# Layer-0 post-norm residual update: last two feature tiles moved from the Vector engine to GpSimd, with the gate pre-applied on the Scalar engine

A Trainium2 kernel in raw Bass, reviewed for correctness before it was run.

## The reference

~~~python
import jax, jax.numpy as jnp
from jax import lax
import numpy as np
D_MODEL = 1024
BATCH = 1
SEQ = 256
DEPTH = 2
GRID_W = 64
CTX_LEN = 256
HEAD_DIM = 64
BRANCH_W = 512
N_BRANCH = 3
A_HEADS = 8
A_KV_HEADS = 2
A_GROUP = A_HEADS // A_KV_HEADS
WINDOW = 128
A_KV_W = A_KV_HEADS * HEAD_DIM
CONV_K = 3
NA_HEADS = 8
NA_ROWS_MAX = 8
NA_COLS = 16
ROPE_BASE = 10000.0
IN_SIZES = (BRANCH_W, A_KV_W, A_KV_W, BRANCH_W, BRANCH_W, BRANCH_W, BRANCH_W, BRANCH_W, BRANCH_W, N_BRANCH * D_MODEL)
IN_COLS = sum(IN_SIZES)
FFN_DENSE = 2816
N_EXPERTS = 8
TOP_K = 2
FFN_EXPERT = 3584
MOE_BLOCK = 128
N_DENSE = (DEPTH + 1) // 2
N_MOE = DEPTH // 2
RMS_EPS = 1e-6
kernel_name = "hybrid_gated_window_conv_natten_moe_dit"
def rmsnorm(x, g):
    xf = x.astype(jnp.float32)
    y = xf * lax.rsqrt(jnp.mean(xf * xf, axis=-1, keepdims=True) + RMS_EPS)
    return (y * g.astype(jnp.float32)).astype(x.dtype)
def modulate(h, shift, scale):
    return h * (1 + scale) + shift
def split_cols(z):
    parts, off = [], 0
    for n in IN_SIZES:
        parts.append(z[..., off:off + n])
        off += n
    return parts
def to_heads(t, n_heads):
    return t.reshape(t.shape[0], t.shape[1], n_heads, HEAD_DIM)
def axial_rope_tables(n_tokens, dtype):
    pos = jnp.arange(n_tokens)
    row = (pos // GRID_W).astype(jnp.float32)
    col = (pos % GRID_W).astype(jnp.float32)
    half = HEAD_DIM // 2
    inv = 1.0 / (ROPE_BASE ** (jnp.arange(0, half, 2, dtype=jnp.float32) / half))
    ar = row[:, None] * inv[None]
    ac = col[:, None] * inv[None]
    ang = jnp.concatenate([ar, ar, ac, ac], axis=-1)[:, None, :]
    return jnp.cos(ang).astype(dtype), jnp.sin(ang).astype(dtype)
def axial_rope(t, cos, sin):
    half, quarter = HEAD_DIM // 2, HEAD_DIM // 4
    def rot(u):
        return jnp.concatenate([-u[..., quarter:], u[..., :quarter]], axis=-1)
    rotated = jnp.concatenate([rot(t[..., :half]), rot(t[..., half:])], axis=-1)
    return t * cos + rotated * sin
def joint_softmax(parts, sink=None):
    m = parts[0].max(axis=-1, keepdims=True)
    for s in parts[1:]:
        m = jnp.maximum(m, s.max(axis=-1, keepdims=True))
    if sink is not None:
        m = jnp.maximum(m, sink)
    es = [jnp.exp(s - m) for s in parts]
    den = es[0].sum(axis=-1, keepdims=True)
    for e in es[1:]:
        den = den + e.sum(axis=-1, keepdims=True)
    if sink is not None:
        den = den + jnp.exp(sink - m)
    return [e / den for e in es]
def window_gqa(q, k, v, kc, vc, sink):
    b, s = q.shape[:2]
    nb = s // WINDOW
    scale = HEAD_DIM ** -0.5
    qb = q.reshape(b, nb, WINDOW, A_KV_HEADS, A_GROUP, HEAD_DIM)
    def band(t):
        tp = jnp.pad(t.reshape(b, nb, WINDOW, A_KV_HEADS, HEAD_DIM), ((0, 0), (1, 1), (0, 0), (0, 0), (0, 0)))
        return jnp.concatenate([tp[:, :-2], tp[:, 1:-1], tp[:, 2:]], axis=2)
    kb, vb = band(k), band(v)
    qpos = jnp.arange(s).reshape(nb, WINDOW)
    kpos = (jnp.arange(nb)[:, None] - 1) * WINDOW + jnp.arange(3 * WINDOW)[None]
    valid = ((jnp.abs(qpos[:, :, None] - kpos[:, None, :]) <= WINDOW)
             & (kpos[:, None, :] >= 0) & (kpos[:, None, :] < s))
    s_win = jnp.einsum('bnqkgd,bnjkd->bnkgqj', qb, kb, preferred_element_type=jnp.float32) * scale
    s_win = jnp.where(valid[None, :, None, None], s_win, -jnp.inf)
    s_ctx = jnp.einsum('bnqkgd,bjkd->bnkgqj', qb, kc, preferred_element_type=jnp.float32) * scale
    sk = sink.astype(jnp.float32).reshape(A_KV_HEADS, A_GROUP)[:, :, None, None]
    p_win, p_ctx = joint_softmax([s_win, s_ctx], sk)
    o = (jnp.einsum('bnkgqj,bnjkd->bnqkgd', p_win.astype(vb.dtype), vb)
         + jnp.einsum('bnkgqj,bjkd->bnqkgd', p_ctx.astype(vc.dtype), vc))
    return o.reshape(b, s, A_HEADS * HEAD_DIM)
def context_gqa(q, k, v, sink):
    b, n = q.shape[:2]
    qg = q.reshape(b, n, A_KV_HEADS, A_GROUP, HEAD_DIM)
    s = jnp.einsum('blkgd,bjkd->bkglj', qg, k, preferred_element_type=jnp.float32) * HEAD_DIM ** -0.5
    sk = sink.astype(jnp.float32).reshape(A_KV_HEADS, A_GROUP)[:, :, None, None]
    (p,) = joint_softmax([s], sk)
    o = jnp.einsum('bkglj,bjkd->blkgd', p.astype(v.dtype), v)
    return o.reshape(b, n, A_HEADS * HEAD_DIM)
def short_conv(x_in, gate_b, gate_c, w):
    u = gate_c * x_in
    v = lax.conv_general_dilated(u, w[:, None, :].astype(u.dtype), window_strides=(1,),
                                 padding=((CONV_K // 2, CONV_K // 2),),
                                 dimension_numbers=('NWC', 'WIO', 'NWC'),
                                 feature_group_count=u.shape[-1])
    return gate_b * v
def neighbourhood_attn(q, k, v, kc, vc, rpb):
    b, s = q.shape[:2]
    rows = s // GRID_W
    kr = min(NA_ROWS_MAX, rows)
    kcn = NA_COLS
    scale = HEAD_DIM ** -0.5
    qg = q.reshape(b, rows, GRID_W, NA_HEADS, HEAD_DIM)
    kg = k.reshape(b, rows, GRID_W, NA_HEADS, HEAD_DIM)
    vg = v.reshape(b, rows, GRID_W, NA_HEADS, HEAD_DIM)
    r = jnp.arange(rows)
    row_idx = jnp.clip(r - kr // 2, 0, rows - kr)[:, None] + jnp.arange(kr)[None]
    k_rows = kg[:, row_idx]
    v_rows = vg[:, row_idx]
    col = jnp.arange(GRID_W)
    col_start = jnp.clip(col - kcn // 2, 0, GRID_W - kcn)
    col_ok = (col[None, :] >= col_start[:, None]) & (col[None, :] < col_start[:, None] + kcn)
    dr = row_idx - r[:, None] + NA_ROWS_MAX - 1
    dc = jnp.clip(col[None, :] - col[:, None], -(kcn - 1), kcn - 1) + kcn - 1
    bias = rpb.astype(jnp.float32)[:, dr[:, None, :, None], dc[None, :, None, :]]
    bias = jnp.where(col_ok[None, None, :, None, :], bias, -jnp.inf).transpose(1, 0, 2, 3, 4)
    s_nb = jnp.einsum('brqhd,brkjhd->brhqkj', qg, k_rows, preferred_element_type=jnp.float32) * scale + bias[None]
    s_nb = s_nb.reshape(b, rows, NA_HEADS, GRID_W, kr * GRID_W)
    s_ctx = jnp.einsum('brqhd,bjhd->brhqj', qg, kc, preferred_element_type=jnp.float32) * scale
    p_nb, p_ctx = joint_softmax([s_nb, s_ctx])
    p_nb = p_nb.reshape(b, rows, NA_HEADS, GRID_W, kr, GRID_W)
    o = (jnp.einsum('brhqkj,brkjhd->brqhd', p_nb.astype(v_rows.dtype), v_rows)
         + jnp.einsum('brhqj,bjhd->brqhd', p_ctx.astype(vc.dtype), vc))
    return o.reshape(b, s, NA_HEADS * HEAD_DIM)
def context_mha(q, k, v):
    s = jnp.einsum('blhd,bjhd->bhlj', q, k, preferred_element_type=jnp.float32) * HEAD_DIM ** -0.5
    (p,) = joint_softmax([s])
    o = jnp.einsum('bhlj,bjhd->blhd', p.astype(v.dtype), v)
    return o.reshape(q.shape[0], q.shape[1], NA_HEADS * HEAD_DIM)
def branch_merge(o_a, o_b, o_c, gate_pre, b_gate, w_branch, w_out):
    o = jnp.stack([o_a, o_b, o_c], axis=-2)
    proj = jnp.einsum('bnrc,rcd->bnrd', o, w_branch)
    g = jax.nn.sigmoid(gate_pre.reshape(*gate_pre.shape[:-1], N_BRANCH, D_MODEL) + b_gate.reshape(N_BRANCH, D_MODEL))
    return jnp.sum(g * proj, axis=-2) @ w_out
def mixer_sublayer(hx, hc, cos, sin, w_in, b_gate, sink, conv_w, rpb, w_branch, w_out, with_ctx_out):
    qa, ka, va, ux, gbx, gcx, qn, kn, vn, gx = split_cols(hx @ w_in)
    qa_c, ka_c, va_c, uc, gbc, gcc, qn_c, kn_c, vn_c, gc = split_cols(hc @ w_in)
    ka_c, va_c = to_heads(ka_c, A_KV_HEADS), to_heads(va_c, A_KV_HEADS)
    kn_c, vn_c = to_heads(kn_c, NA_HEADS), to_heads(vn_c, NA_HEADS)
    o_a = window_gqa(axial_rope(to_heads(qa, A_HEADS), cos, sin), axial_rope(to_heads(ka, A_KV_HEADS), cos, sin),
                     to_heads(va, A_KV_HEADS), ka_c, va_c, sink)
    o_b = short_conv(ux, gbx, gcx, conv_w)
    o_c = neighbourhood_attn(to_heads(qn, NA_HEADS), to_heads(kn, NA_HEADS), to_heads(vn, NA_HEADS), kn_c, vn_c, rpb)
    y_x = branch_merge(o_a, o_b, o_c, gx, b_gate, w_branch, w_out)
    if not with_ctx_out:
        return y_x, None
    o_a_c = context_gqa(to_heads(qa_c, A_HEADS), ka_c, va_c, sink)
    o_b_c = short_conv(uc, gbc, gcc, conv_w)
    o_c_c = context_mha(to_heads(qn_c, NA_HEADS), kn_c, vn_c)
    y_c = branch_merge(o_a_c, o_b_c, o_c_c, gc, b_gate, w_branch, w_out)
    return y_x, y_c
def swiglu(h, w_gu, w_dn):
    g, u = jnp.split(h @ w_gu, 2, axis=-1)
    return (jax.nn.silu(g) * u) @ w_dn
def moe_swiglu(xt, w_router, b_router, w_gu, w_dn):
    t = xt.shape[0]
    logits = (xt @ w_router).astype(jnp.float32) + b_router.astype(jnp.float32)
    top_v, top_e = lax.top_k(logits, TOP_K)
    gates = jax.nn.softmax(top_v, axis=-1)
    n_assign = t * TOP_K
    e_flat = top_e.reshape(-1)
    tok_flat = jnp.repeat(jnp.arange(t, dtype=jnp.int32), TOP_K)
    g_flat = gates.reshape(-1)
    order = jnp.argsort(e_flat)
    e_s, tok_s, g_s = e_flat[order], tok_flat[order], g_flat[order]
    counts = jnp.bincount(e_flat, length=N_EXPERTS)
    padded = (counts + MOE_BLOCK - 1) // MOE_BLOCK * MOE_BLOCK
    start = jnp.cumsum(counts) - counts
    ends = jnp.cumsum(padded)
    pstart = ends - padded
    dest = pstart[e_s] + jnp.arange(n_assign) - start[e_s]
    n_blocks = -(-n_assign // MOE_BLOCK) + N_EXPERTS
    n_rows = n_blocks * MOE_BLOCK
    row_tok = jnp.full((n_rows,), t, jnp.int32).at[dest].set(tok_s)
    row_gate = jnp.zeros((n_rows,), jnp.float32).at[dest].set(g_s)
    block_e = jnp.clip(jnp.searchsorted(ends, jnp.arange(n_blocks) * MOE_BLOCK, side='right'), 0, N_EXPERTS - 1)
    x_pad = jnp.concatenate([xt, jnp.zeros((1, xt.shape[1]), xt.dtype)], axis=0)
    xb = x_pad[row_tok].reshape(n_blocks, MOE_BLOCK, xt.shape[1])
    def expert_block(args):
        xblk, e = args
        g, u = jnp.split(xblk @ w_gu[e], 2, axis=-1)
        return (jax.nn.silu(g) * u) @ w_dn[e]
    yb = lax.map(expert_block, (xb, block_e)).reshape(n_rows, xt.shape[1])
    yb = yb * row_gate[:, None].astype(yb.dtype)
    return jnp.zeros((t + 1, xt.shape[1]), yb.dtype).at[row_tok].add(yb)[:t]
def channel_mixer(h, layer, w_gu_dense, w_dn_dense, w_router, b_router, w_gu_moe, w_dn_moe):
    if layer % 2 == 0:
        return swiglu(h, w_gu_dense[layer // 2], w_dn_dense[layer // 2])
    b, n, d = h.shape
    i = layer // 2
    return moe_swiglu(h.reshape(b * n, d), w_router[i], b_router[i], w_gu_moe[i], w_dn_moe[i]).reshape(b, n, d)
def setup_inputs(seed: int = 0) -> dict:
    key = jax.random.key(seed)
    ks = jax.random.split(key, 24)
    D = D_MODEL
    def nrm(k, shape, s):
        return jax.random.normal(k, shape, jnp.float32) * s
    return {
        "x": nrm(ks[0], (BATCH, SEQ, D), 1.0),
        "c": nrm(ks[1], (BATCH, D), 1.0),
        "ctx": nrm(ks[2], (BATCH, CTX_LEN, D), 1.0),
        "c_ctx": nrm(ks[3], (D,), 1.0),
        "w_ada": nrm(ks[4], (DEPTH, D, 6 * D), 0.5 * D ** -0.5),
        "b_ada": nrm(ks[5], (DEPTH, 6 * D), 0.02),
        "g_pre_mix": 1.0 + nrm(ks[6], (DEPTH, D), 0.02),
        "g_post_mix": 1.0 + nrm(ks[7], (DEPTH, D), 0.02),
        "g_pre_ffn": 1.0 + nrm(ks[8], (DEPTH, D), 0.02),
        "g_post_ffn": 1.0 + nrm(ks[9], (DEPTH, D), 0.02),
        "w_in": nrm(ks[10], (DEPTH, D, IN_COLS), D ** -0.5),
        "b_gate": nrm(ks[11], (DEPTH, N_BRANCH * D), 0.02),
        "sink": nrm(ks[12], (DEPTH, A_HEADS), 0.5),
        "conv_w": nrm(ks[13], (DEPTH, CONV_K, BRANCH_W), CONV_K ** -0.5),
        "rpb": nrm(ks[14], (DEPTH, NA_HEADS, 2 * NA_ROWS_MAX - 1, 2 * NA_COLS - 1), 0.1),
        "w_branch": nrm(ks[15], (DEPTH, N_BRANCH, BRANCH_W, D), BRANCH_W ** -0.5),
        "w_out": nrm(ks[16], (DEPTH, D, D), D ** -0.5),
        "w_gu_dense": nrm(ks[17], (N_DENSE, D, 2 * FFN_DENSE), D ** -0.5),
        "w_dn_dense": nrm(ks[18], (N_DENSE, FFN_DENSE, D), FFN_DENSE ** -0.5),
        "w_router": nrm(ks[19], (N_MOE, D, N_EXPERTS), D ** -0.5),
        "b_router": nrm(ks[20], (N_MOE, N_EXPERTS), 0.01),
        "w_gu_moe": nrm(ks[21], (N_MOE, N_EXPERTS, D, 2 * FFN_EXPERT), D ** -0.5),
        "w_dn_moe": nrm(ks[22], (N_MOE, N_EXPERTS, FFN_EXPERT, D), FFN_EXPERT ** -0.5),
    }
def reference(x, c, ctx, c_ctx, w_ada, b_ada, g_pre_mix, g_post_mix, g_pre_ffn, g_post_ffn, w_in, b_gate,
              sink, conv_w, rpb, w_branch, w_out, w_gu_dense, w_dn_dense, w_router, b_router, w_gu_moe, w_dn_moe):
    cos, sin = axial_rope_tables(x.shape[1], x.dtype)
    h_ctx = ctx
    for l in range(DEPTH):
        update_ctx = l < DEPTH - 1
        mod_x = (jax.nn.silu(c) @ w_ada[l] + b_ada[l])[:, None, :]
        mod_c = jax.nn.silu(c_ctx) @ w_ada[l] + b_ada[l]
        sh1, sc1, gt1, sh2, sc2, gt2 = jnp.split(mod_x, 6, axis=-1)
        csh1, csc1, cgt1, csh2, csc2, cgt2 = jnp.split(mod_c, 6, axis=-1)
        hx = modulate(rmsnorm(x, g_pre_mix[l]), sh1, sc1)
        hc = modulate(rmsnorm(h_ctx, g_pre_mix[l]), csh1, csc1)
        y_x, y_c = mixer_sublayer(hx, hc, cos, sin, w_in[l], b_gate[l], sink[l], conv_w[l], rpb[l],
                                  w_branch[l], w_out[l], update_ctx)
        x = x + gt1 * rmsnorm(y_x, g_post_mix[l])
        hx = modulate(rmsnorm(x, g_pre_ffn[l]), sh2, sc2)
        x = x + gt2 * rmsnorm(channel_mixer(hx, l, w_gu_dense, w_dn_dense, w_router, b_router, w_gu_moe, w_dn_moe), g_post_ffn[l])
        if update_ctx:
            h_ctx = h_ctx + cgt1 * rmsnorm(y_c, g_post_mix[l])
            hc = modulate(rmsnorm(h_ctx, g_pre_ffn[l]), csh2, csc2)
            h_ctx = h_ctx + cgt2 * rmsnorm(channel_mixer(hc, l, w_gu_dense, w_dn_dense, w_router, b_router, w_gu_moe, w_dn_moe), g_post_ffn[l])
    return x
_drawn_inputs = setup_inputs
def setup_inputs(seed=0):
    import zlib
    import numpy as np
    out = dict(_drawn_inputs(seed))
    spreads = {}
    factors = {'g_post_mix': 2.933,
     'g_post_ffn': 6.484,
     'b_gate': 3.424,
     'sink': 8.0,
     'rpb': 8.0,
     'b_router': 3.46}
    for name, (base, spread) in spreads.items():
        noise = np.random.default_rng([zlib.crc32(name.encode()), seed]).standard_normal(out[name].shape)
        drawn = base * np.exp(spread * noise) if base else spread * noise
        out[name] = __import__('jax').numpy.asarray(drawn.astype(out[name].dtype))
    for name, factor in factors.items():
        out[name] = (out[name] * factor).astype(out[name].dtype)
    return out
~~~

## The kernel before

This version passed the check below.

Parts that the change does not touch are left out, as marked.

~~~python
import numpy as np
import concourse.bass as bass
from concourse import mybir
from contextlib import ExitStack
F32 = mybir.dt.float32
F32R = mybir.dt.float32r
I32 = mybir.dt.int32
ALU = mybir.AluOpType
ACT = mybir.ActivationFunctionType
AX = mybir.AxisListType
P = 128
D = 1024
KT = D // P
SEQ = 256
TOK = 512
HD = 64
BW = 512
BT = BW // P
DEPTH = 2
WINDOW = 128
GRID_W = 64
NA_COLS = 16
RPB_R, RPB_C = 15, 31
FFN_D = 2816
FFN_E = 3584
NE = 8
EPS = 1e-6
BIG = 1e30
F_HALF = (12, 10)
CAP = 96
TG = CAP // 32
GU_GROUPS = FFN_E // 512
GU_SLABS = 4 * GU_GROUPS
FE_T = FFN_E // P
DN_SLABS = FE_T // 2
JOB_SLABS = GU_SLABS + DN_SLABS
RAW_E = 14
MAX_JOBS = max(sum(-(-n // CAP) for n in ([256] * a + [193] * b + [97] * c + [max(0, 512 - 256 * a - 193 * b - 97 * c)]))
               + NE - 1 - a - b - c for a in range(3) for b in range(3) for c in range(6) if 256 * a + 193 * b + 97 * c <= 512)
N_LIST = MAX_JOBS + 1
MIN_JOBS = NE
V_GPRE, V_GPOST, V_GPREF, V_GPOSTF, V_BGATE, V_BADA, V_CONV, V_SINK = 0, 8, 16, 24, 32, 56, 104, 116
V_ALL = 124
# ... lines 44 to 96 left out
ADA_SLABS = 24
ADA_FIRST = 8
ADA_FFN = sum(F_HALF)
ADA_MIXER = [(0, s) for s in range(ADA_FIRST, ADA_SLABS)] + [(1, s) for s in range(ADA_SLABS - ADA_FFN)]
ADA_ORDER = [s for i in range(ADA_FIRST // 2) for s in (i, ADA_FIRST // 2 + i)]
ADA_BESIDE_A = 8
PLANS = [mixer_plan(ADA_MIXER), mixer_plan([])]
DN_STAGE = KT
def spread(steps, slots):
    out, done = [], 0
    for n, st in enumerate(steps):
        want = (n + 1) * slots // len(steps)
        out.append((list(range(done, want)), st))
        done = want
    return out
def build_program(nc, a, out):
    ctx = ExitStack()
    with ctx:
        def sb(name, shape, dt=F32):
            return ctx.enter_context(nc.sbuf_tensor(name, shape, dt))
        def sem(name):
            return ctx.enter_context(nc.semaphore(name))
        raw = sb("raw", [P, 2, 2048])
        dense = ExitStack()
        opr = dense.enter_context(nc.sbuf_tensor("opr", [P, 12288], F32R))
        hx = dense.enter_context(nc.sbuf_tensor("hx", [P, 2, KT, TOK], F32R))
        wsp = dense.enter_context(nc.sbuf_tensor("wsp", [P, 4, 2, 1024], F32R))
        dense.close()
        slabs = sb("slabs", [P, RAW_E, 2048])
        slab_e = [slabs[:, n, :] for n in [4, 5, 6, 7, 8, 9, 10, 11, 12, 13, 0, 1, 2, 3]]
        xm = sb("xm", [P, 2, KT, SEQ])
        M = sb("M", [P, 14336])
        def view(t, at, *shape):
# ... lines 130 to 133 left out
            if len(shape) == 3:
                v = v.rearrange("p (a b c) -> p a b c", b=shape[1], c=shape[2])
            return v
        o_br = [view(opr, 4096 * r, 2, BT, TOK) for r in range(3)]
        m_sp = view(opr, 0, 2, KT, TOK)
        hF = view(opr, 0, 2, 12, TOK)
        qa = view(M, 0, BT, TOK)
        ka = view(M, 2048, TOK)
        V = view(M, 2560, 4, P + BW)
        qn = view(M, 5120, BT, TOK)
        kn = view(M, 7168, BT, TOK)
        cv = view(M, 5120, BT, TOK)
        cu = view(M, 7168, 2, TOK)
        ob = view(M, 8192, 2, TOK)
        vat = view(M, 8192, TOK)
        y = view(M, 5120, KT, TOK)
        bias = view(M, 9216, 2, 2, 256)
        hf2 = view(M, 9216, 2, TOK)
        pr = view(M, 10240, 2, TOK)
        sq = view(M, 10240, 2, TOK)
        c32 = view(M, 12288, KT, 32)
        sq4 = view(M, 9216, 4, TOK)
        adr_s, adr_a, adr_c, adr_f = (view(M, c, 2, 256) for c in (0, 9216, 2048, 4096))
        ada_s = [view(M, 512 + 2048 * j, 2048) for j in range(4)]
        ada_a = [xm[:, h, :, :].rearrange("p a b -> p (a b)") for h in range(2)]
        ada_c = view(M, 0, 2048)
        ada_f = [view(M, 2048 * j, 2048) for j in range(2)]
        def ada_rows(n):
            return (adr_a if n < ADA_BESIDE_A else adr_c)[:, n % 2, :]
        prT = view(M, 11264, 2, 4, P)
        rs = view(M, 11264, TOK)
        sd = view(M, 11776, TOK)
        gt = view(M, 12800, 2, TOK)
        gt3 = view(M, 12800, 3, TOK)
# ... lines 168 to 199 left out
        mod = sb("mod", [P, 2, 6, KT, 2])
        am = sb("am", [P, 4, KT, 2])
        bgh = sb("bgh", [P, 24])
        st = sb("st", [P, 4, 5])
        wr = sb("wr", [P, KT, NE])
        br = sb("br", [P, NE])
# ... lines 206 to 208 left out
        xs = nc.dram_tensor("moe_rows", (MAX_JOBS + 1, CAP, D), F32).ap()
        ys = nc.dram_tensor("moe_out", (MAX_JOBS, TG, 32, D), F32).ap()
        pp = [ctx.enter_context(nc.psum_tensor(f"pp{i}", [P, 512], F32)) for i in range(2)]
        S = [ctx.enter_context(nc.psum_tensor(f"S{i}", [P, 512], F32)) for i in range(2)]
        T = [ctx.enter_context(nc.psum_tensor(f"T{i}", [P, 512], F32)) for i in range(2)]
        O = [ctx.enter_context(nc.psum_tensor(f"O{i}", [P, 512], F32)) for i in range(2)]
        cols_bank = T + O
        raw_full = [sem(f"raw_full{i}") for i in range(2)]
        ada_full, first_mod = [sem(f"ada_full{j}") for j in range(4)], sem("first_mod")
        hi_done, lo_done = sem("hi_done"), sem("lo_done")
        tile_done = sem("tile_done")
        taken = [sem(f"taken{i}") for i in range(2)]
        consts_in, vec_in = sem("consts_in"), sem("vec_in")
        x_in, x_back, rc_in = [sem("x_in0"), sem("x_in1")], sem("x_back"), sem("rc_in")
        c_ready, eps_ready = sem("c_ready"), sem("eps_ready")
        row_copied, cols_done, mod_ready = sem("row_copied"), sem("cols_done"), sem("mod_ready")
        sq_done, sum_done, sd_done = sem("sq_done"), sem("sum_done"), sem("sd_done")
        sq_added = sem("sq_added")
        scaled, affine, h_split = sem("scaled"), sem("affine"), sem("h_split")
        x_upd = sem("x_upd")
        ob_split, m_split = sem("ob_split"), sem("m_split")
        scores_done, pre_done, exp_done = sem("scores_done"), sem("pre_done"), sem("exp_done")
        probs_done, pT_done, pT_copied, pv_done = sem("probs_done"), sem("pT_done"), sem("pT_copied"), sem("pv_done")
        o_hi, o_split = sem("o_hi"), sem("o_split")
        bias_in, bias_ready = [sem("bias_in0"), sem("bias_in1")], sem("bias_ready")
        silu_done, gu_taken, hF_done = sem("silu_done"), sem("gu_taken"), sem("hF_done")
        act_self, dve_self, pool_self = sem("act_self"), sem("dve_self"), sem("pool_self")
        rt_pe, rt_act, rt_dve, routed, ht_copied = sem("rt_pe"), sem("rt_act"), sem("rt_dve"), sem("routed"), sem("ht_copied")
        zeroed, zero_out, pos_ready, xs_in, x_full, y_out = (sem(n) for n in ("zeroed", "zero_out", "pos_ready", "xs_in", "x_full", "y_out"))
        rows_back = [[sem(f"rows_back{c}{n}") for n in range(2)] for c in range(2)]
        ys_ready = sem("ys_ready")
        f_y, f_tok, f_sq, f_sum, f_sd, f_diag, f_t = (sem(n) for n in ("f_y", "f_tok", "f_sq", "f_sum", "f_sd", "f_diag", "f_t"))
        y_bank = [S + T, pp + O]
        og_ready, og_T, og_copied = sem("og_ready"), sem("og_T"), sem("og_copied")
# ... lines 243 to 279 left out
        N_SLABS = len(order)
        N_UNITS = units()
# ... lines 282 to 291 left out
        def plan_mixer(l):
# ... lines 293 to 302 left out
            for slots, (what, i, u) in flow:
                gu, ga = None if u is None or what == "ada" else u_mix[l] + u, None
                t += 1
                use[bank] += 1
# ... lines 307 to 309 left out
                elif gu is not None:
                    last_use[gu] = t
                    if what == "vn":
                        last_use[gu + 1] = t
                rows.append(dict(slots=slots, scale=rows[-1]["slots"] if rows else [], what=what, i=i, u=gu, g=ga, t=t, bank=bank,
                                 use=use[bank], l=l))
                bank = 1 - bank
# ... lines 317 to 334 left out
        T_DENSE, USE_DENSE = t, list(use)
# ... lines 336 to 396 left out
        def _(sp):
# ... lines 398 to 415 left out
            for k in (0, KT // 2):
                sp.dma_start(xm[:, :, k:k + KT // 2, :], a["x_both"][:, :, k:k + KT // 2, :]).then_inc(x_in[k // 4], 16)
            for j in range(4):
                load_ada(j)
# ... lines 420 to 462 left out
            for k in (0, KT // 2):
                sp.wait_ge(x_upd, 8 * 3 + k + KT // 2)
                sp.dma_start(out[:, k:k + KT // 2, :], xm[:, 0, k:k + KT // 2, :]).then_inc(out_done, 16)
            sp.wait_ge(out_done, 32)
        @block.gpsimd
        def _(pool):
            own = Own(pool, pool_self)
            pool.memset(eps[:], EPS).then_inc(eps_ready, 1)
            pool.memset(mean[:], 1.0 / D).then_inc(eps_ready, 1)
            own.link(pool.memset(sel[:], 0.0))
            for n in range(3):
                own.link(pool.affine_select(out=sel[:], in_=sel[:], compare_op=ALU.not_equal, fill=1.0,
                                            base=-32 * n, pattern=[[-1, 2]], channel_multiplier=1))
            pool.affine_select(out=sel[:], in_=sel[:], compare_op=ALU.not_equal, fill=1.0,
                               base=-96, pattern=[[-1, 2]], channel_multiplier=1).then_inc(eps_ready, 1)
            def mask_bias(l, head):
                pool.wait_ge(bias_in[head % 2], 16 * (4 * l + head // 2 + 1))
                bv = bias[:, head % 2, :, :].rearrange("p a (b c) -> p (a b) c", c=GRID_W)
                cm = cmask[:].rearrange("p (a c) -> p a c", a=1).to_broadcast([P, 8, GRID_W])
                pool.tensor_tensor(bv, bv, cm, ALU.add).then_inc(bias_ready, 1)
                pool.wait_ge(bias_ready, head_base[l, 1] + head + 1)
            for head in range(8):
                mask_bias(0, head)
            pool.wait_ge(x_upd, 8)
            pool.memset(zero, 0.0).then_inc(zeroed, 1)
            pool.wait_ge(zeroed, 1)
            for j in range(MAX_JOBS + 1):
                pool.dma_start(xs[j], zero[0:CAP, :]).then_inc(zero_out, 16)
            for j in range(MAX_JOBS):
                pool.dma_start(ys[j].rearrange("g p n -> (g p) n"), zero[0:CAP, :]).then_inc(zero_out, 16)
            for head in range(8):
                mask_bias(1, head)
            xs_rows, ys_rows = xs.rearrange("a p n -> (a p) n"), ys.rearrange("a g p n -> (a g p) n")
            pool.wait_ge(zero_out, 16 * (2 * MAX_JOBS + 1))
            pool.wait_ge(pos_ready, 1)
            pool.wait_ge(ht_copied, 4)
            for c in range(2):
                for n in range(2):
                    pool.indirect_dma_start(out=xs_rows, out_offset=bass.IndirectOffsetOnAxis(ap=posi[:, 2 * c + n:2 * c + n + 1], axis=0),
                                            in_=ht[:, n, :], in_offset=None).then_inc(xs_in, 16)
            pool.wait_ge(ys_ready, 1)
            for n in range(2):
                for c in range(2):
                    pool.indirect_dma_start(out=back[c][n], out_offset=None, in_=ys_rows,
                                            in_offset=bass.IndirectOffsetOnAxis(ap=posi[:, 2 * c + n:2 * c + n + 1], axis=0)
                                            ).then_inc(rows_back[c][n], 16)
        @block.scalar
        def _(act):
            own = Own(act, act_self)
            nxt = [0]
            def split_hi(slot, rslot, half, w, gval, tdep):
                if half == 0:
                    act.wait_ge(raw_full[rslot], gval)
                if tdep is not None:
                    act.wait_ge(tile_done, tdep)
                act.activation(wsp[:, slot, 0, 0:w], raw[:, rslot, half * w:half * w + w], ACT.Copy
                               ).then_inc(hi_done, 1)
            def split_to(u, row=None):
                while nxt[0] <= u and nxt[0] < N_UNITS and (row is None or ready(nxt[0], row)):
                    n = nxt[0]
                    split_hi(n % 4, n // 2 % 2, n % 2, width[n], 16 * (n // 4 + 1), last_use[n - 4] if n >= 4 else None)
# ... lines 524 to 526 left out
                    split_to(nxt[0] + 1)
                    return
                for h in range(2):
                    u = u0 + 2 * (s + 1) + h
                    td = t0 + 6 * i + (-1, 1)[s] + h if gated else t0 + 4 * i + 2 * s - 1 + h
                    split_hi(u % 4, u // 2 % 2, h, w, 16 * (u // 4 + 1) + 16 * i, td)
                if last:
                    nxt[0] += 2
            def use_table(func):
                act.activation(tab[:], eps[0:1, :], func)
            act.wait_ge(vec_in, 32)
            act.activation(cf[:], cc[:], ACT.Tanh, scale=0.5).then_inc(c_ready, 1)
            def norm_root(n, N):
                act.wait_ge(sum_done, 8 * (n + 1))
                act.activation(sd[:, 0:N], O[1][:, 0:N], ACT.Sqrt, bias=eps[:]).then_inc(sd_done, 1)
            def square(src, n, k, N):
                if n in (1, 3, 5) and k >= 2:
                    act.wait_ge(sq_added, 7 * (n // 2) + k - 1)
                elif n:
                    act.wait_ge(sum_done, 8 * n + k - 1)
                elif k >= 4:
                    act.wait_ge(sum_done, k - 3)
                dst = sq[:, k % 2, 0:N] if n else sq4[:, k % 4, 0:N]
                if len(src.shape) == 3:
                    dst = dst.rearrange("p (a b) -> p a b", b=SEQ)
                act.activation(dst, src, ACT.Square).then_inc(sq_done, 1)
            def start():
                act.wait_ge(eps_ready, 3)
                use_table(ACT.Sqrt)
                for k in range(KT):
                    act.wait_ge(x_in[k // 4], 16)
                    square(xm[:, :, k, :], 0, k, TOK)
                norm_root(0, TOK)
                def rows(i):
                    for j in (2 * i, 2 * i + 1):
                        act.wait_ge(tile_done, j + 1)
                        act.activation(adr_s[:, j % 2, :], S[j % 2][:, 0:256], ACT.Copy).then_inc(row_copied, 1)
                rows(0)
                for i in range(ADA_FIRST // 2):
# ... lines 566 to 570 left out
                    if i == 1:
                        split_to(1)
                act.wait_ge(mod_ready, 1)
                use_table(ACT.Exp)
            def affine_step(n, l, which, N, k):
                act.wait_ge(scaled, 8 * (n // 2) + k + 1)
                for s in range(N // SEQ):
                    c = slice(SEQ * s, SEQ * s + SEQ)
                    dst = hfa[:, k, :] if n == 6 else hx[:, 0, k, c]
                    act.activation(dst, gt[:, k % 2, c], ACT.Identity, bias=mod[:, l, 3 * which, k, s:s + 1]
                                   ).then_inc(affine, 1)
            def prenorm(n, l, which, N, hcount):
                for k in range(KT):
                    act.wait_ge(x_upd, 8 * hcount[0] + k + 1)
                    square(xm[:, :, k, :] if N == TOK else xm[:, 0, k, :], n, k, N)
                norm_root(n, N)
                act.wait_ge(mod_ready, (1, 2, 3, 3)[n // 2])
                for k in range(KT):
                    affine_step(n, l, which, N, k)
                use_table((None, ACT.Silu, ACT.Exp, ACT.Exp)[n // 2])
            def load_bias(l, head):
                act.dma_start(bias[:, head % 2, :, :], a["rpb_rows"][l, head]).then_inc(bias_in[head % 2], 16)
            def attn(l, b, s):
                units = attn_units(l)
                nqt = (TOK if l == 0 else SEQ) // P
                for half in range(2):
                    n = 2 * (s - 1) + half
                    if 0 <= n < len(units):
# ... lines 599 to 603 left out
                        act.activation(prT[:, half, 0:kts, :], T[half][:, 0:kts * P].rearrange("p (a b) -> p a b", b=P),
                                       ACT.Copy).then_inc(pT_copied, 1)
                for half in range(2):
                    n = 2 * s + half
                    if n < len(units):
                        tt, qt, _ = units[n]
                        w = unit_base[l, b] + n
                        N = TOK if qt < 2 else SEQ
                        sc = st[:, w % 4, :]
                        act.wait_ge(pre_done, w + 1)
                        if b == 1 and qt == 1 and tt < 3:
# ... lines 615 to 622 left out
                if 0 <= 2 * (s - 3) < len(units) and units[2 * (s - 3)][1] == nqt - 1:
                    tt = units[2 * (s - 3)][0]
                    ot = otile_base[l, b] + tt
                    act.wait_ge(pv_done, unit_base[l, b] + 2 * (s - 3) + 2)
                    act.activation(o_br[2 * b][:, 0, tt, 0:nqt * P], O[ot % 2][:, 0:nqt * P], ACT.Copy).then_inc(o_hi, 1)
            def mixer(l, nn, hcount):
                nq = TOK if l == 0 else SEQ
                for row in mixer_steps[l]:
# ... lines 631 to 635 left out
                    src = pp[bank]
                    def take(dst, s=None, scale=1.0, func=ACT.Copy, **kw):
                        act.wait_ge(tile_done, row["t"])
                        act.activation(dst, s if s is not None else src[:, 0:nq], func, scale=scale, **kw
                                       ).then_inc(taken[bank], 1)
                    if what == "ada":
# ... lines 642 to 651 left out
                    elif what == "qa":
                        take(qa[:, i, 0:nq], scale=HD ** -0.5)
                    elif what == "qn":
                        if i == 0:
                            act.wait_ge(ob_split, 4 * (l + 1))
                        take(qn[:, i, 0:nq], scale=HD ** -0.5)
                    elif what == "kn":
                        take(kn[:, i, :], src[:, :])
# ... lines 660 to 673 left out
                    elif what == "gx":
                        r, n = i
                        if n >= 2 or r:
                            wait_taken(act, step_of[l, "br", (r, n - 2) if n >= 2 else (r - 1, n + 6)])
                        take(gt[:, n % 2, 0:nq], func=ACT.Tanh, scale=0.5, bias=bgh[:, 8 * r + n:8 * r + n + 1])
                    elif what == "wout":
                        act.wait_ge(tile_done, row["t"])
                        if i == 0:
                            use_table(ACT.Sqrt)
                        if i == 0 and l == 0:
                            act.wait_ge(m_split, 8)
                            act.dma_start(xm[:], a["x_both"]).then_inc(x_back, 16)
                        square(src[:, 0:nq], nn, i, nq)
                        act.activation(y[:, i, 0:nq], src[:, 0:nq], ACT.Copy).then_inc(taken[bank], 1)
                    if what in ("ada", "br") or (l == 1 and what == "gx"):
                        split_to(N_UNITS, row)
                norm_root(nn, nq)
            def ffn():
                for h in range(2):
                    u0, t0, nF = u_gu[h], t_gu[h], F_HALF[h]
                    split_to(u0 + 1)
                    n = nF // 2
                    nxt[0] = u0 + 4 * (n - 1) + 2
                    def body(i, last):
                        for s in range(2):
                            stage_ahead(u0, True, t0, 1024, i, s, last)
                            act.wait_ge(tile_done, t0 + 6 * i + 3 * s + 1)
                            act.activation(gt[:, s, :], S[s][:, :], ACT.Silu).then_inc(silu_done, 1)
                            act.wait_ge(tile_done, t0 + 6 * i + 3 * s + 3)
                            act.activation(adr_f[:, s, :], pp[s][:, 0:256], ACT.Copy).then_inc(taken[s], 1)
                    body.own_per = 0
                    loop(act, n, body)
                    u0, t0 = u_dn[h], t_dn[h]
                    w = nF * P // 2
                    if h == 0:
# ... lines 709 to 711 left out
                        def body(i, last):
                            for s in range(2):
                                stage_ahead(u0, False, t0, w, i, s, last)
                                act.wait_ge(tile_done, t0 + 4 * i + 2 * s + 2)
                                act.wait_ge(zero_out, 16 * (2 * MAX_JOBS + 1))
                                act.activation(y[:, bass.ds(2 * i + s, 1), :], pp[s][:, :].rearrange("p (a b) -> p a b", a=1),
                                               ACT.Copy).then_inc(taken[s], 1)
                        body.own_per = 0
                        loop(act, n, body)
                    else:
                        use_table(ACT.Sqrt)
                        for n in range(KT):
                            split_to(u0 + 2 * n + 3)
                            act.wait_ge(taken[n % 2], use_dn[1] + n // 2 + 1)
                            square(y[:, n, :], 3, n, TOK)
                norm_root(3, TOK)
            start()
            mixer(0, 1, None)
            prenorm(2, 0, 1, TOK, (0, 1))
            ffn()
            prenorm(4, 1, 0, TOK, (1, 2))
            mixer(1, 5, None)
            wait_taken(act, step_of[1, "rope_q", 3])
            act.dma_start(ctab[:], a["routing"]).then_inc(rc_in, 16)
            prenorm(6, 1, 1, SEQ, (2, 3))
            for n in range(4):
                act.wait_ge(rt_pe, n + 2)
                act.activation(ht[:, n // 2, 512 * (n % 2):512 * (n % 2) + 512], [pp[0], pp[1], S[0], S[1]][n][:, :],
                               ACT.Copy).then_inc(ht_copied, 1)
            act.wait_ge(rt_dve, 1)
            act.activation(rt[:, 8:10], rt[:, 10:12], ACT.Exp).then_inc(rt_act, 1)
            act.wait_ge(routed, 1)
            last = act.value_load(jobs[0:1, N_LIST + 1:N_LIST + 2], min_val=MIN_JOBS - 1, max_val=MAX_JOBS - 1)
            def take_rows(j):
                act.wait_ge(e_gath, j + 1)
                for n in range(2):
                    act.activation(xg[:, 4 * n:4 * n + 4, :], pp[n][:, 0:4 * CAP].rearrange("p (a b) -> p a b", b=CAP),
                                   ACT.Copy).then_inc(e_xg, 1)
            take_rows(0)
            def expert_slab(e, i):
                act.dma_start(slab_e[i % RAW_E], a["w_moe"][bass.ds(e * JOB_SLABS + i, 1), :, :]
                              .rearrange("a p n -> (a p) n")).then_inc(e_raw[i % RAW_E], 16)
            def channels(j, first=False, more=True):
# ... lines 755 to 757 left out
                for u in range(JOB_SLABS if more else JOB_SLABS - RAW_E):
# ... lines 759 to 764 left out
                    if u == GU_SLABS + 7:
                        take_rows(j + 1)
                    if u % 4 < 3 or u >= GU_SLABS:
                        continue
                    q = u // 4
# ... lines 770 to 772 left out
                    if first and q in (3, 5):
                        n = (q - 3) // 2
                        act.wait_ge(og_T, n + 1)
                        act.activation(og[:, :, P * n:P * n + P], pp[1][:, 0:TG * P].rearrange("p (a b) -> p a b", b=P),
                                       ACT.Copy).then_inc(og_copied, 1)
            def job(j, first=False):
                channels(j, first)
                act.wait_ge(e_used, j * JOB_SLABS + (RAW_E + JOB_SLABS))
                act.wait_ge(y_out, j * 64 + 64)
                act.activation(yb[:, 0:2, :], O[0][:, :].rearrange("p (a b) -> p a b", b=256), ACT.Copy).then_inc(e_yb, 1)
                act.activation(yb[:, 2, :], O[1][:, 0:256], ACT.Copy).then_inc(e_yb, 1)
                act.wait_ge(e_yb, j * 2 + 4)
                for c in range(4):
# ... lines 786 to 790 left out
            act.wait_ge(y_out, last * 64 + 64)
            act.activation(tab[:], eps[0:1, :], ACT.Copy).then_inc(ys_ready, 1)
            channels(last, more=False)
            act.activation(tab[:], eps[0:1, :], ACT.Sqrt)
            act.wait_ge(e_used, last * JOB_SLABS + (RAW_E + JOB_SLABS))
            act.activation(yb[:, 0:2, :], O[0][:, :].rearrange("p (a b) -> p a b", b=256), ACT.Copy).then_inc(e_yb, 1)
            for n in range(2):
                for h in range(2):
# ... lines 799 to 801 left out
            for n in range(2):
                act.wait_ge(f_sum, n + 1)
                act.activation(rt[:, 178 + n:179 + n], rt[:, 204 + n:205 + n], ACT.Sqrt, scale=1.0 / D, bias=eps[:]).then_inc(f_sd, 1)
        @block.vector
        def _(dve):
# ... lines 807 to 812 left out
            def split_to(u, row=None):
                while nxt[0] <= u and nxt[0] < N_UNITS and (row is None or ready(nxt[0], row)):
                    n = nxt[0]
                    split_lo(n + 1, n % 4, n // 2 % 2, n % 2, width[n])
# ... lines 817 to 836 left out
            def am_part(l, part, k0=0, n=KT):
                v = (V_GPRE, V_GPOST, V_GPREF, V_GPOSTF)[part] + k0
                gv = vec[:, l, v:v + n].rearrange("p (a c) -> p a c", c=1).to_broadcast([P, n, 2])
                dst, src = am[:, part, k0:k0 + n, :], mod[:, l, 3 * (part // 2) + 1 + part % 2, k0:k0 + n, :]
                if part % 2 == 0:
                    return dve.scalar_tensor_tensor(dst, src, 1.0, gv, ALU.add, ALU.mult)
                return dve.tensor_tensor(dst, src, gv, ALU.mult)
            def gate_bias(l):
                dve.tensor_scalar(bgh[:], vec[:, l, V_BGATE:V_BGATE + 24], 0.5, None, ALU.mult).then_inc(mod_ready, 1)
            def add_square(n, k, N):
                if k < 1:
                    return
                dve.wait_ge(sq_done, 8 * n + k + 1)
                if k > 1:
                    dve.wait_ge(sq_added, 7 * (n // 2) + k)
                dve.tensor_tensor(rs[:, 0:N], sq[:, 0, 0:N] if k == 1 else rs[:, 0:N], sq[:, k % 2, 0:N], ALU.add
                                  ).then_inc(sq_added, 2 if k == 1 else 1)
            def scale_step(n, which, N, k):
                ns = N // SEQ
                if k >= 2:
# ... lines 857 to 859 left out
                for s in range(ns):
                    c = slice(SEQ * s, SEQ * s + SEQ)
                    ins = dve.scalar_tensor_tensor(gt[:, k % 2, c], xm[:, s, k, :], am[:, 2 * which, k, s:s + 1],
                                                   rs[:, c], ALU.mult, ALU.mult)
                    if s == ns - 1:
                        ins.then_inc(scaled, 1)
                    else:
                        own.mark(ins)
            def lo_step(n, l, which, N, k):
                ns = N // SEQ
                dve.wait_ge(affine, aff[0] + (k + 1) * ns)
                for s in range(ns):
                    c = slice(SEQ * s, SEQ * s + SEQ)
                    ins = dve.scalar_tensor_tensor(hx[:, 1, k, c], gt[:, k % 2, c], mod[:, l, 3 * which, k, s:s + 1],
                                                   hx[:, 0, k, c], ALU.add, ALU.subtract)
                    if s == ns - 1:
# ... lines 876 to 878 left out
            def start():
                gate_bias(0)
                dve.wait_ge(sd_done, 1)
                own.link(dve.reciprocal(rs[:], sd[:]))
                for i in range(ADA_FIRST // 2):
                    dve.wait_ge(cols_done, 2 * i + 2)
# ... lines 885 to 892 left out
                    if i == 1:
                        split_to(1)
                aff[0] += KT * 2
            def prenorm(n, l, which, N):
                dve.wait_ge(sd_done, n + 1)
                own.link(dve.reciprocal(rs[:, 0:N], sd[:, 0:N]))
                for k in range(KT + 1):
                    if k < KT:
                        scale_step(n, which, N, k)
                    if k >= 1 and n < 6:
                        lo_step(n, l, which, N, k - 1)
                aff[0] += KT * (N // SEQ)
            aff = [0]
            def postnorm(n, l, which, N, src):
                dve.wait_ge(sd_done, n + 1)
                own.link(dve.reciprocal(rs[:, 0:N], sd[:, 0:N]))
                if n == 1:
                    dve.wait_ge(x_back, 16)
                at = {}
                for k in range(KT + 1):
                    if k < KT:
                        if k >= 3:
                            dve.wait_ge(x_upd, 8 * pm[0] + k - 2)
                        at[k] = own.mark(dve.tensor_tensor(gt3[:, k % 3, 0:N], src[:, k, 0:N], rs[:, 0:N], ALU.mult))
                    if k:
                        dve.wait_ge(dve_self, at[k - 1])
                        for s in range(N // SEQ):
                            c = slice(SEQ * s, SEQ * s + SEQ)
                            ins = dve.scalar_tensor_tensor(xm[:, s, k - 1, :], gt3[:, (k - 1) % 3, c], am[:, 2 * which + 1, k - 1, s:s + 1],
                                                           xm[:, s, k - 1, :], ALU.mult, ALU.add)
                            if s == N // SEQ - 1:
                                ins.then_inc(x_upd, 1)
                            else:
                                own.mark(ins)
                pm[0] += 1
            pm = [0]
            def scale_probs(l, b, s):
                units = attn_units(l)
                for half in range(2):
                    n = 2 * s + half
                    if n < len(units):
                        w = unit_base[l, b] + n
                        N = TOK if units[n][1] < 2 else SEQ
                        sc = st[:, w % 4, :]
                        dve.wait_ge(exp_done, w + 1)
                        if b == 0:
                            own.link(dve.tensor_tensor(sc[:, 2:3], sc[:, 2:3], sc[:, 3:4], ALU.add))
                        own.link(dve.reciprocal(sc[:, 4:5], sc[:, 2:3]))
                        dve.tensor_scalar(pr[:, half, 0:N], pr[:, half, 0:N], sc[:, 4:5], None, ALU.mult).then_inc(probs_done, 1)
            def attn(l, b, s):
                units = attn_units(l)
                nqt = (TOK if l == 0 else SEQ) // P
                for half in range(2):
                    n = 2 * s + half
                    if n < len(units):
                        tt, qt, _ = units[n]
                        w = unit_base[l, b] + n
                        N = TOK if qt < 2 else SEQ
                        sc = st[:, w % 4, :]
                        bank = S[half]
                        dve.wait_ge(scores_done, w + 1)
                        if qt < 2:
                            if b == 0:
                                c = slice(P, 2 * P) if qt == 0 else slice(0, P)
                                own.link(dve.tensor_tensor(bank[:, c], bank[:, c], wmask[:, qt, :], ALU.add))
                            else:
# ... lines 959 to 974 left out
            def mixer(l):
                nq = TOK if l == 0 else SEQ
                mg = xm[:].rearrange("p s (h k) c -> p (s h) (k c)", k=2) if l == 0 else xm[:, 1, :, :]
                for row in mixer_steps[l]:
                    for b, s in row["scale"]:
                        scale_probs(l, b, s)
                    for b, s in row["slots"]:
# ... lines 982 to 1036 left out
                    elif what == "wout":
                        add_square(4 * l + 1, i - 1, nq)
                    if what in ("ada", "br") or (l == 1 and what == "gx"):
                        split_to(N_UNITS, row)
            def ffn():
# ... lines 1042 to 1080 left out
            for part in (1, 2):
                own.link(am_part(0, part))
            am_part(0, 3).then_inc(mod_ready, 1)
            postnorm(1, 0, 0, TOK, y)
            prenorm(2, 0, 1, TOK)
# ... lines 1086 to 1096 left out
            L = rt[:, 16:32].rearrange("p (a b) -> p a b", b=NE)
# ... lines 1098 to 1100 left out
            AS = rt[:, 80:96].rearrange("p (a b) -> p a b", b=NE)
# ... lines 1102 to 1122 left out
            own.link(dve.tensor_scalar(rt[:, 98:100], rt[:, 8:10], 1.0, None, ALU.add))
            own.link(dve.reciprocal(rt[:, 4:6], rt[:, 98:100]))
            own.link(dve.tensor_tensor(rt[:, 6:8], rt[:, 4:6], rt[:, 8:10], ALU.mult))
            dve.wait_ge(rt_pe, 6)
# ... lines 1127 to 1211 left out
            for k in range(KT):
                dve.wait_ge(f_t, k // 2 + 1)
                dve.scalar_tensor_tensor(xm[:, 0, k, :], y_bank[0][k // 2][:, SEQ * (k % 2):SEQ * (k % 2) + SEQ],
                                         am[:, 3, k, 0:1], xm[:, 0, k, :], ALU.mult, ALU.add).then_inc(x_upd, 1)
        @block.tensor
        def _(pe):
# ... lines 1218 to 1233 left out
            def norm_sum_added(n, N):
                pe.wait_ge(sq_added, 7 * (n // 2) + 7)
                mm(O[1][:, 0:N], mean[:], rs[:, 0:N], start=True, stop=False).then_inc(sum_done, 4)
                pe.wait_ge(sq_done, 8 * n + 8)
                mm(O[1][:, 0:N], mean[:], sq[:, 1, 0:N], start=False, stop=True).then_inc(sum_done, 4)
# ... lines 1239 to 1278 left out
            def attn(l, b, s):
                units = attn_units(l)
                base = unit_base[l, b]
                if 2 * s < len(units):
# ... lines 1283 to 1294 left out
                    N = (TOK - k0) // 2
# ... lines 1296 to 1333 left out
            def mixer(l, nn, hs):
                nq = TOK if l == 0 else SEQ
                for row in mixer_steps[l]:
# ... lines 1337 to 1384 left out
                    else:
# ... lines 1386 to 1396 left out
                        N = TOK if what in ("ka", "va", "kn") else nq
# ... lines 1398 to 1649 left out
def _shape_constants():
# ... lines 1651 to 1664 left out
    cs = np.stack([np.tile(np.cos(ang).T, (2, 1)), np.tile(np.sin(ang).T, (2, 1))], axis=1).astype(np.float32)
# ... lines 1666 to 1670 left out
    cmask = np.tile(np.where(ok, 0.0, -BIG), (2, 1))
# ... lines 1672 to 1705 left out
def kernel(**inputs):
# ... lines 1707 to 1711 left out
    aps = {k: nc.dram_tensor(f"in_{k}", v.shape, _mybir.dt.from_np(v.dtype), kind="ExternalInput").ap()
           for k, v in arrays.items()}
    out = nc.dram_tensor("out_x", (P, KT, SEQ), _mybir.dt.float32, kind="ExternalOutput").ap()
# ... lines 1715 to 1719 left out
~~~

## The change

The two layer-0 post-norms cover all 512 tokens and run entirely on the Vector engine, so the change hands feature tiles 6 and 7 to the otherwise idle GpSimd. The Scalar engine first multiplies those two tiles of `y` in place by the modulated gate in `am`. GpSimd then multiplies by the reciprocal root `rs` into a scratch tile `gtp` and adds the result to `xm`. The Vector engine handles tiles 0 to 5 and, once GpSimd reports, issues two small memsets that keep the `x_upd` count at eight per post-norm.

~~~diff
--- before.py
+++ after.py
@@ -145,8 +145,9 @@
         cv = view(M, 5120, BT, TOK)
         cu = view(M, 7168, 2, TOK)
         ob = view(M, 8192, 2, TOK)
         vat = view(M, 8192, TOK)
+        gtp = view(M, 4608, TOK)
         y = view(M, 5120, KT, TOK)
         bias = view(M, 9216, 2, 2, 256)
         hf2 = view(M, 9216, 2, TOK)
         pr = view(M, 10240, 2, TOK)
@@ -223,8 +224,10 @@
         c_ready, eps_ready = sem("c_ready"), sem("eps_ready")
         row_copied, cols_done, mod_ready = sem("row_copied"), sem("cols_done"), sem("mod_ready")
         sq_done, sum_done, sd_done = sem("sq_done"), sem("sum_done"), sem("sd_done")
         sq_added = sem("sq_added")
+        rs_ready, x_pool, pool_t = sem("rs_ready"), sem("x_pool"), sem("pool_t")
+        y_scaled = sem("y_scaled")
         scaled, affine, h_split = sem("scaled"), sem("affine"), sem("h_split")
         x_upd = sem("x_upd")
         ob_split, m_split = sem("ob_split"), sem("m_split")
         scores_done, pre_done, exp_done = sem("scores_done"), sem("pre_done"), sem("exp_done")
@@ -480,17 +483,28 @@
                 bv = bias[:, head % 2, :, :].rearrange("p a (b c) -> p (a b) c", c=GRID_W)
                 cm = cmask[:].rearrange("p (a c) -> p a c", a=1).to_broadcast([P, 8, GRID_W])
                 pool.tensor_tensor(bv, bv, cm, ALU.add).then_inc(bias_ready, 1)
                 pool.wait_ge(bias_ready, head_base[l, 1] + head + 1)
+            def postnorm_last(n):
+                pool.wait_ge(rs_ready, n // 2 + 1)
+                pool.wait_ge(y_scaled, 4 * (n // 2) + 4)
+                for k in range(KT - 2, KT):
+                    if n > 1 or k > KT - 2:
+                        pool.wait_ge(x_pool, 2 * (n // 2) + k - (KT - 2))
+                    pool.tensor_tensor(gtp, y[:, k, :], rs, ALU.mult).then_inc(pool_t, 1)
+                    pool.wait_ge(pool_t, 2 * (n // 2) + k - (KT - 2) + 1)
+                    pool.tensor_tensor(xm[:, :, k, :], xm[:, :, k, :], gtp.rearrange("p (a b) -> p a b", b=SEQ), ALU.add).then_inc(x_pool, 1)
             for head in range(8):
                 mask_bias(0, head)
+            postnorm_last(1)
             pool.wait_ge(x_upd, 8)
             pool.memset(zero, 0.0).then_inc(zeroed, 1)
             pool.wait_ge(zeroed, 1)
             for j in range(MAX_JOBS + 1):
                 pool.dma_start(xs[j], zero[0:CAP, :]).then_inc(zero_out, 16)
             for j in range(MAX_JOBS):
                 pool.dma_start(ys[j].rearrange("g p n -> (g p) n"), zero[0:CAP, :]).then_inc(zero_out, 16)
+            postnorm_last(3)
             for head in range(8):
                 mask_bias(1, head)
             xs_rows, ys_rows = xs.rearrange("a p n -> (a p) n"), ys.rearrange("a g p n -> (a g p) n")
             pool.wait_ge(zero_out, 16 * (2 * MAX_JOBS + 1))
@@ -538,8 +552,14 @@
             act.activation(cf[:], cc[:], ACT.Tanh, scale=0.5).then_inc(c_ready, 1)
             def norm_root(n, N):
                 act.wait_ge(sum_done, 8 * (n + 1))
                 act.activation(sd[:, 0:N], O[1][:, 0:N], ACT.Sqrt, bias=eps[:]).then_inc(sd_done, 1)
+            def scale_last(which):
+                act.wait_ge(mod_ready, 2)
+                for k in range(KT - 2, KT):
+                    for s in range(2):
+                        c = slice(SEQ * s, SEQ * s + SEQ)
+                        act.activation(y[:, k, c], y[:, k, c], ACT.Copy, scale=am[:, 2 * which + 1, k, s:s + 1]).then_inc(y_scaled, 1)
             def square(src, n, k, N):
                 if n in (1, 3, 5) and k >= 2:
                     act.wait_ge(sq_added, 7 * (n // 2) + k - 1)
                 elif n:
@@ -687,8 +707,10 @@
                         act.activation(y[:, i, 0:nq], src[:, 0:nq], ACT.Copy).then_inc(taken[bank], 1)
                     if what in ("ada", "br") or (l == 1 and what == "gx"):
                         split_to(N_UNITS, row)
                 norm_root(nn, nq)
+                if l == 0:
+                    scale_last(0)
             def ffn():
                 for h in range(2):
                     u0, t0, nF = u_gu[h], t_gu[h], F_HALF[h]
                     split_to(u0 + 1)
@@ -724,8 +746,9 @@
                             split_to(u0 + 2 * n + 3)
                             act.wait_ge(taken[n % 2], use_dn[1] + n // 2 + 1)
                             square(y[:, n, :], 3, n, TOK)
                 norm_root(3, TOK)
+                scale_last(1)
             start()
             mixer(0, 1, None)
             prenorm(2, 0, 1, TOK, (0, 1))
             ffn()
@@ -904,14 +927,20 @@
                 aff[0] += KT * (N // SEQ)
             aff = [0]
             def postnorm(n, l, which, N, src):
                 dve.wait_ge(sd_done, n + 1)
-                own.link(dve.reciprocal(rs[:, 0:N], sd[:, 0:N]))
                 if n == 1:
                     dve.wait_ge(x_back, 16)
+                mine = KT if N == SEQ else KT - 2
+                ins = dve.reciprocal(rs[:, 0:N], sd[:, 0:N])
+                if N == SEQ:
+                    own.link(ins)
+                else:
+                    ins.then_inc(rs_ready, 1)
+                    dve.wait_ge(rs_ready, n // 2 + 1)
                 at = {}
-                for k in range(KT + 1):
-                    if k < KT:
+                for k in range(mine + 1):
+                    if k < mine:
                         if k >= 3:
                             dve.wait_ge(x_upd, 8 * pm[0] + k - 2)
                         at[k] = own.mark(dve.tensor_tensor(gt3[:, k % 3, 0:N], src[:, k, 0:N], rs[:, 0:N], ALU.mult))
                     if k:
@@ -923,8 +952,11 @@
                             if s == N // SEQ - 1:
                                 ins.then_inc(x_upd, 1)
                             else:
                                 own.mark(ins)
+                for k in range(mine, KT):
+                    dve.wait_ge(x_pool, 2 * (n // 2) + k - mine + 1)
+                    dve.memset(st[0:1, k - mine, 0:1], 0.0).then_inc(x_upd, 1)
                 pm[0] += 1
             pm = [0]
             def scale_probs(l, b, s):
                 units = attn_units(l)
~~~

## The check

The check is the build for the chip, then a run in the instruction-level simulator with its race detector on. The run must end, and the outputs must be finite and agree with the reference within bounds. The ways it can end:

A. it passes
B. a data race: two accesses to the same memory (SBUF, PSUM or DRAM) that nothing orders, a PSUM bank conflict among them
C. a semaphore race: a wait that different increments can meet, or an increment or clear that is not ordered with a wait and can change what the wait sees
D. deadlock or hang: instructions wait on each other for ever, whether the build finds the cycle, the simulator stops, or the run times out
E. NaN or inf turns up in an output or on the way
F. wrong values: finite, but they differ from the reference by more than the check allows
G. a read of memory that was never written or still holds another tile's data, or an access out of bounds
H. the build refuses the kernel: no space, an operand or instruction that the hardware rules do not allow, or a check of the builder such as low-precision accumulation
I. the chip stops the program with an error

## The review, before the run

**Counts**

- `rs_ready` rises once per layer-0 post-norm. The waits `n // 2 + 1` give 1 and 2.
- `y_scaled` rises by 4 per call. GpSimd waits for 4, then 8.
- `pool_t` and `x_pool` rise by 2 per call. For n=1 GpSimd waits `pool_t` 1 and 2, and `x_pool` 1 before tile 7. For n=3 it waits `x_pool` 2 and 3, and `pool_t` 3 and 4.
- The Vector engine waits `x_pool` at 1, 2, then 3, 4.
- `x_upd` gets six increments plus two memsets, so the `8 * hcount[0] + k + 1` waits still mean the same tiles.

**Deadlock**

The chain is Vector `rs_ready` and Scalar `y_scaled`, then GpSimd, then Vector. `scale_last` needs `mod_ready` 2. That comes from `am_part(0, 3)`, which the Vector engine issues before `postnorm(1, ...)`. All layer-0 bias masking precedes `postnorm_last(1)`, and layer-1 masking follows `postnorm_last(3)`. No cycle.

**Memory**

- `gtp` occupies M 4608–5120. It overlaps the tail of `V` (2560–5120), which is dead by then; `rs_ready` follows `sd_done`, which follows attention. `adr_f` ends at 4608 and `y` starts at 5120. Layer 1 rewrites `V` only after `x_upd`.
- `xm`: the reload wait `dve.wait_ge(x_back, 16)` now stands before the reciprocal, so `rs_ready` also covers GpSimd's access.
- `rs`: it is next overwritten after the next `sd_done`, which needs `x_upd` and hence GpSimd's finish.
- `zero`: its memset waits `x_upd` 8, after both GpSimd reads of `y`.
- `am`: parts 1 and 2 are linked and part 3 raises `mod_ready`, so the Scalar reads are ordered. Layer-1 overwrites should come after `x_pool`.
- `st`: the dummy writes hit columns that attention has finished with. The second pair is ordered by the `x_upd` waits inside `postnorm(3)`.

**Shapes and arithmetic**

`gtp` as `[P, 2, 256]` matches `xm[:, :, k, :]`. The gate is per token half `s`, as before. The three factors are only multiplied in another order. Copy with a per-partition scale is within what an ACTIVATE takes.

**The doubtful place: `scale_last(0)` reading `y[:, 7, :]`**

In the `wout` row i=7 the Scalar engine runs `square(src[:, 0:nq], nn, i, nq)`, raising `sq_done` to 16. Only then does it run `act.activation(y[:, i, 0:nq], src[:, 0:nq], ACT.Copy).then_inc(taken[bank], 1)`.

`norm_root` waits `sum_done` 16. TensorE produces that from `pe.wait_ge(sq_done, 8 * n + 8)`, which follows the square but not the copy behind it. The `mod_ready` wait comes from Vector work that has waited at most for `sq_done` 15. Nothing shown waits for that last `taken`. The `sd_done` increment comes after the copy, but `scale_last` does not wait on anything derived from it.

So the copy into tile 7 and the in-place read and write of tile 7 are ordered only by Scalar program order. Tile 6 is covered, because its copy precedes square 7.

The kernel does not rely on program order elsewhere. The Vector post-norm waits on `dve_self` for its own product and on `x_upd` before reusing `gt3`. The new GpSimd code waits on `pool_t` between its own two operations. The Trainium skill's VectorE page says a same-engine read-after-write is not made safe by the pipeline drain, and that page reports the stale read for a ScalarE accumulator output too.

Before the change tile 7 was read by the Vector engine after `sd_done`, which the Scalar engine raises behind the copy. Moving the reader onto the Scalar engine lost that edge.

`scale_last(1)` is safe. There the Vector engine writes `y`, and the Scalar engine waits `taken[n % 2]` before squaring each tile.

The least trusted place is the first `scale_last`, tile 7. The values would probably come out right in an in-order simulation, so the race detector is what would object. The remaining doubt is whether it accepts same-engine order on ScalarE.

Chances: A 0.33, B 0.55, C 0.02, D 0.03, E 0.01, F 0.02, G 0.01, H 0.03, I 0.00.

Forecast: B

## The result

The version failed with a data race.

~~~text
RaceCondition: Single-core race (core 0)
READ(M) without proper synchronization with prior op WRITE(M) which is Activation instruction #383, but this READ is only synchronized with Activation instructions through #382.
Prior Instruction I-2038 : ACT Activation out=[dt.float32@M_set+8704:[[14336, 128], [1, 512]]] in=[dt.float32@pp1_set:[[512, 128], [1, 512]], 0, 1, 0] func=ActivationFunctionType.Copy  update:S[taken1]++1
Current Instruction I-2044 : ACT Activation out=[dt.float32@M_set+8704:[[14336, 128], [1, 256]]] in=[dt.float32@M_set+8704:[[14336, 128], [1, 256]], 0, dt.float32@am_set+30:[[64, 128], [1, 1]], 0] func=ActivationFunctionType.Copy  update:S[y_scaled]++1
~~~

## The repair

A later version passed the same check. Against the failing version:

~~~diff
--- before.py
+++ after.py
@@ -703,18 +703,20 @@
                         if i == 0 and l == 0:
                             act.wait_ge(m_split, 8)
                             act.dma_start(xm[:], a["x_both"]).then_inc(x_back, 16)
                         square(src[:, 0:nq], nn, i, nq)
                         act.activation(y[:, i, 0:nq], src[:, 0:nq], ACT.Copy).then_inc(taken[bank], 1)
                     if what in ("ada", "br") or (l == 1 and what == "gx"):
                         split_to(N_UNITS, row)
                 norm_root(nn, nq)
                 if l == 0:
+                    for k in (KT - 2, KT - 1):
+                        wait_taken(act, step_of[0, "wout", k])
                     scale_last(0)
             def ffn():
                 for h in range(2):
                     u0, t0, nF = u_gu[h], t_gu[h], F_HALF[h]
                     split_to(u0 + 1)
                     n = nF // 2
                     nxt[0] = u0 + 4 * (n - 1) + 2
                     def body(i, last):
                         for s in range(2):
~~~

## Why

**The fault.** In the layer-0 `wout` row with i=7 the Scalar engine runs two instructions in this order:

- `square(src[:, 0:nq], nn, i, nq)`, which raises `sq_done`;
- `act.activation(y[:, i, 0:nq], src[:, 0:nq], ACT.Copy).then_inc(taken[bank], 1)`, which writes tile 7 of `y`.

After the rows come `norm_root(nn, nq)` and then the new `scale_last(0)`. That function reads and rewrites tiles 6 and 7 of `y` in place on the same engine. Its only wait is `act.wait_ge(mod_ready, 2)`.

**The message, decoded.** `y` begins at column 5120 of `M`, so tile 7 begins at 5120 + 7·512 = 8704. That is the `M_set+8704` of both instructions. The prior one writes 512 columns from `pp1` and updates `taken1`, which makes it the `wout` copy of tile 7. The current one reads 256 columns. Its scale is `am_set+30`, and `am[:, 1, 7, 0]` lies at 1·16 + 7·2 = 30. It is therefore `scale_last(0)` at k=7, s=0.

**What the Scalar engine knew by then.** For n=1, `norm_root` waits for `sum_done` 16. Its last 4 come behind `pe.wait_ge(sq_done, 8 * n + 8)`, which is `sq_done` 16, raised by the square of tile 7. The copy stands directly behind that square. An order that reaches #382 and stops short of #383 fits exactly this.

The `mod_ready` wait adds nothing. The Vector engine issues `am_part(0, 3)` after its own `wout` rows, and there `add_square` gets no further than tile 6, which needs `sq_done` 15. The copy's own signal is `taken`, and no wait on it stood between the write and the read.

Tile 6 was not reported although its scaling is issued first. Its copy precedes the square of tile 7, so the known order already covers it.

Before the change tile 7 was read by the Vector engine in `postnorm`, after `dve.wait_ge(sd_done, n + 1)`. The Scalar engine raises `sd_done` from the `Sqrt` behind the copy. The new reader sits on the Scalar engine and waits for nothing that follows the copy.

**The repair.** It adds, before `scale_last(0)`:

`for k in (KT - 2, KT - 1):`
`wait_taken(act, step_of[0, "wout", k])`

The wait for tile 7 is the one that matters. By its name and arguments it waits on the increment attached to the writing instruction, so the read cannot start before that write has completed. This is a cure and does not merely silence the check. The body of `wait_taken` is left out above, but it is already called with `step_of` entries elsewhere. The wait for tile 6 looks redundant by the count above; no run with only the tile 7 wait is shown.

The repair touches nothing else, and that version passed. The GpSimd half, `gtp`, `rs_ready`, `pool_t`, `x_pool` and the two memsets into `st` therefore have no part in the fault. `scale_last(1)` also stayed as it was. The Scalar engine there waits on `taken[n % 2]` before squaring each tile of `y`.

**Not settled.** The TensorE call for the n=1 sum is left out above. That `sum_done` carries the order up to #382 is read from `norm_sum_added` and fits the message.

## On a chip

No run on a chip is shown. The Trainium skill's VectorE page measured stale same-engine reads with no semaphore between two back-to-back Vector operations, reports the same for a ScalarE accumulator output used by the next operation, and found that one intervening Vector operation removes the stale read. Here the `Sqrt` and the two tile 6 scalings stand between the write and the read, which by analogy makes harm less likely; ScalarE at this distance is not covered by anything shown, so the question stays open.

## The review in hindsight

The review named the right letter, buffer, tile and pair of instructions. The deciding step was following each wait back to the instruction that satisfies it: `norm_root` waits for a sum that depends on the square, "but not the copy behind it", and `mod_ready` rests on at most `sq_done` 15. That one-instruction gap is what the tool printed as #382 against #383. Its account of why tile 6 and `scale_last(1)` are safe agrees with the message and with the repaired version, which passed with `scale_last(1)` unchanged.

One sentence claims too much: "The kernel does not rely on program order elsewhere." Large parts of the kernel are left out above, so only the shown Vector and GpSimd places that the review names support it.

The review also did not count the three Scalar activations between the write and the read. They do not alter the check's verdict, but they bear on whether a chip would go wrong.

## What to carry to other kernels

When work moves to another engine, list for each buffer which semaphore ordered the old reader, and ask whether the new reader has an equivalent wait. If the new reader lands on the engine that wrote the data, do not count on program order, which did not satisfy the race detector here on the Scalar engine: check for a wait that the increment attached to the writing instruction itself, or to a later compute instruction of that engine, must satisfy, or for an explicit drain between the two. A semaphore raised by the instruction just before the write says nothing about the write.
